# A change to a kernel

A Trainium2 kernel in Tile. Each change is traced through the code before it is run; then its result is given, and at the end why.

## The inputs

From the reference program:

~~~python
D_MODEL = 1024
BATCH = 1
SEQ = 256
DEPTH = 2
N_MIXERS = 3
GDN_DK = 128
GDN_DV = 128
GDN_HEADS = D_MODEL // GDN_DK
GDN_CONV = 4
GDN_CHUNK = 64
GDN_QK = GDN_HEADS * GDN_DK
GDN_V = GDN_HEADS * GDN_DV
GDN_IN = 2 * GDN_QK + 2 * GDN_V + 2 * GDN_HEADS
MOBA_DH = 128
MOBA_HEADS = D_MODEL // MOBA_DH
MOBA_BLOCK = 256
MOBA_TOPK = 3
MOBA_QBLOCK = 16
ROPE_THETA = 500000.0
ROPE_DIMS = MOBA_DH // 4
RET_DK = 256
RET_DV = 512
RET_HEADS = D_MODEL // RET_DK
RET_CHUNK = 128
XPOS_BASE = 10000.0
D_FF = ((8 * D_MODEL + 3 * 256 - 1) // (3 * 256)) * 256
DEEPNORM_ALPHA = (2 * DEPTH) ** 0.25
DEEPNORM_BETA = (8 * DEPTH) ** -0.25
LN_EPS = 1e-5
NORM_EPS = 1e-6
NEG_INF = -1e30
F32 = jnp.float32
kernel_name = 'hybrid_gdn_moba_retention_deepnorm'
_drawn_inputs = setup_inputs
def setup_inputs(seed: int = 0) -> dict:
    key = jax.random.key(seed)
    ks = jax.random.split(key, 24)
    n_a = len(range(0, DEPTH, N_MIXERS))
    n_b = len(range(1, DEPTH, N_MIXERS))
    n_c = len(range(2, DEPTH, N_MIXERS))
    def dense(k, shape, fan_in, gain=1.0):
        return jax.random.normal(k, shape, F32) * (gain * fan_in ** -0.5)
    def gain(k, shape):
        return 1.0 + 0.02 * jax.random.normal(k, shape, F32)
    x = jax.random.normal(ks[0], (BATCH, SEQ, D_MODEL), F32)
    a_w_in = dense(ks[1], (n_a, D_MODEL, GDN_IN), D_MODEL)
    a_conv = dense(ks[2], (n_a, GDN_CONV, 2 * GDN_QK + GDN_V), GDN_CONV)
    a_a_log = jnp.log(jax.random.uniform(ks[3], (n_a, GDN_HEADS), F32, 1.0, 16.0))
    dt = jnp.exp(jax.random.uniform(ks[4], (n_a, GDN_HEADS), F32, math.log(1e-3), math.log(1e-1)))
    a_dt_bias = dt + jnp.log(-jnp.expm1(-dt))
    a_norm_g = gain(ks[5], (n_a, GDN_DV))
    a_w_out = dense(ks[6], (n_a, GDN_V, D_MODEL), GDN_V, DEEPNORM_BETA)
    b_w_qkv = dense(ks[7], (n_b, D_MODEL, 3 * MOBA_HEADS * MOBA_DH), D_MODEL)
    b_w_out = dense(ks[8], (n_b, MOBA_HEADS * MOBA_DH, D_MODEL), MOBA_HEADS * MOBA_DH, DEEPNORM_BETA)
    c_w_in = dense(ks[9], (n_c, D_MODEL, 2 * RET_HEADS * RET_DK + 2 * RET_HEADS * RET_DV), D_MODEL)
    c_gn_g = gain(ks[10], (n_c, RET_HEADS * RET_DV))
    c_w_out = dense(ks[11], (n_c, RET_HEADS * RET_DV, D_MODEL), RET_HEADS * RET_DV, DEEPNORM_BETA)
    f_w13 = dense(ks[12], (DEPTH, D_MODEL, 2 * D_FF), D_MODEL)
    f_w2 = dense(ks[13], (DEPTH, D_FF, D_MODEL), D_FF, DEEPNORM_BETA)
    ln1_g = gain(ks[14], (DEPTH, D_MODEL))
    ln1_b = 0.02 * jax.random.normal(ks[15], (DEPTH, D_MODEL), F32)
    ln2_g = gain(ks[16], (DEPTH, D_MODEL))
    ln2_b = 0.02 * jax.random.normal(ks[17], (DEPTH, D_MODEL), F32)
    return {'x': x, 'a_w_in': a_w_in, 'a_conv': a_conv, 'a_a_log': a_a_log, 'a_dt_bias': a_dt_bias,
            'a_norm_g': a_norm_g, 'a_w_out': a_w_out, 'b_w_qkv': b_w_qkv, 'b_w_out': b_w_out,
            'c_w_in': c_w_in, 'c_gn_g': c_gn_g, 'c_w_out': c_w_out, 'f_w13': f_w13, 'f_w2': f_w2,
            'ln1_g': ln1_g, 'ln1_b': ln1_b, 'ln2_g': ln2_g, 'ln2_b': ln2_b}
def setup_inputs(seed=0):
    import zlib
    import numpy as np
    out = dict(_drawn_inputs(seed))
    spreads = {}
    factors = {'a_norm_g': 21.988}
    for name, (base, spread) in spreads.items():
        noise = np.random.default_rng([zlib.crc32(name.encode()), seed]).standard_normal(out[name].shape)
        drawn = base * np.exp(spread * noise) if base else spread * noise
        out[name] = jnp.asarray(drawn.astype(out[name].dtype))
    for name, factor in factors.items():
        out[name] = (out[name] * factor).astype(out[name].dtype)
    return out
~~~

## The kernel

This version passes the check below. Parts that the changes do not touch are left out, as marked.

~~~python
import math
from contextlib import ExitStack
import numpy as np
import concourse.bass as bass
import concourse.tile as tile
from concourse import mybir
from concourse._compat import with_exitstack
F32 = mybir.dt.float32
F32R = mybir.dt.float32r
AF = mybir.ActivationFunctionType
OP = mybir.AluOpType
AX = mybir.AxisListType
P = 128
D = 1024
SEQ = 256
NT = SEQ // P
KT = D // P
H = 8
HC = 2 * H
DFF = 2816
NFF = DFF // P
ALPHA = 4.0 ** 0.25
SCALE = 128.0 ** -0.5
NEG = -1e30
WCOLS = 2048
NB8 = 9
DEBUG = True
NT2 = 6
NRAW = 3
# ... lines 30 to 37 stand in the diff
    nc = tc.nc
    cst = ctx.enter_context(tc.tile_pool(name="cst", bufs=1))
    wp = ctx.enter_context(tc.tile_pool(name="wp", bufs=1))
    big = ctx.enter_context(tc.tile_pool(name="big", bufs=1))
    wk = ctx.enter_context(tc.tile_pool(name="wk", bufs=2))
    psum = ctx.enter_context(tc.tile_pool(name="psum", bufs=1, space=bass.MemoryType.PSUM))
    dram = ctx.enter_context(tc.tile_pool(name="dram", bufs=1, space=bass.MemoryType.DRAM))
    ctx.enter_context(tc.manual_schedule())
    def b8(name, shape, dtype=F32):
        return big.tile(shape, dtype, tag="b8", name=name, bufs=NB8)
    def t2(name, shape=(P, 512)):
        return wk.tile(list(shape), F32, tag="t2", name=name, bufs=NT2)
    def bank(tag, name):
        return psum.tile([P, 512], F32, tag=tag, name=name, bufs=4)
    def quad(tag, name):
        return bank(tag, name).rearrange("p (a b) -> p a b", a=4)
    def act(out_, in_, func=AF.Copy, **kw):
        nc.scalar.activation(out_, in_, func, **kw)
    def tt(out_, a, b, op):
        nc.vector.tensor_tensor(out_, a, b, op=op)
    def stt(out_, a, s, b, op0, op1, **kw):
        nc.vector.scalar_tensor_tensor(out_, a, s, b, op0=op0, op1=op1, **kw)
    def split(hi, lo, src):
        act(hi, src)
        tt(lo, src, hi.bitcast(F32), OP.subtract)
    class Stream:
# ... lines 64 to 69 stand in the diff
            self.raw[i] = wp.tile([P, WCOLS], F32, tag="raw", name=f"raw{i}", bufs=NRAW)
            nc.sync.dma_start(self.raw[i], wst[i])
        def first(self, s):
            if s == 0:
                self.loaded = 1
# ... lines 75 to 103 stand in the diff
                del self.hi[self.freed], self.lo[self.freed]
                self.freed += 1
    ws = Stream()
    threads = []
    def spawn(gen, wait=0):
        threads.append([gen, wait])
    ticks = [0]
    def DBG(*a):
        if DEBUG:
# ... lines 113 to 119 stand in the diff
                try:
                    t[1] += next(t[0])
                except StopIteration:
                    threads.remove(t)
                    break
    done = set()
    def until(*names):
        n = 0
        while not done.issuperset(names):
            tick()
            n += 1
        if n:
            DBG(f"until {names}: {n} idle ticks")
    def drain():
        while threads:
            tick()
    def proj_w(ps, chunk, f, nf):
        w = nf * P
        hi, lo = (c.rearrange("p (k c) -> p k c", c=w) for c in chunk)
        c = slice(f * P, (f + 1) * P)
        n = 0
        for k in range(KT):
# ... lines 142 to 148 stand in the diff
        n = 0
        for j, ch in enumerate(chunks):
            hi, lo = (c.rearrange("p (k c) -> p k c", c=512) for c in ch)
            for k in range(4):
# ... lines 153 to 160 stand in the diff
        oh, ol = ot
        for n in range(2):
            c = slice(n * 512, (n + 1) * 512)
# ... lines 164 to 170 stand in the diff
            lnt[row] = load_gb(row), b8(f"h{row}", [P, 2, D]), b8(f"y{row}", [P, 2, D])
        gb, hnew, yy = lnt[row]
# ... lines 173 to 217 stand in the diff
                            bass.AP(tensor=lnp.tensor, offset=lnp.offset + 2 * row * D, ap=[[0, P], [1, 2 * D]]))
        return gb
    def new_acc(name):
        return [[bank("A", f"{name}{t}{n}") for n in range(2)] for t in range(2)]
    xraw = b8("xraw", [P, KT, SEQ])
    for s in range(4):
        nc.sync.dma_start(xraw[:, 2 * s:2 * s + 2], xT[:, 2 * s:2 * s + 2])
        ws.first(s)
    wg = cst.tile([P, KT, 16], F32, name="wg")
    nc.sync.dma_start(wg, wgate)
    ws.load()
    al = cst.tile([P, 2, H], F32, name="al")
    nc.sync.dma_start(al[:, 0], bass.AP(tensor=alog.tensor, offset=alog.offset, ap=[[0, P], [1, H]]))
    nc.sync.dma_start(al[:, 1], bass.AP(tensor=dtb.tensor, offset=dtb.offset, ap=[[0, P], [1, H]]))
    cw = cst.tile([P, 24, 4], F32, name="cw")
    nc.sync.dma_start(cw, conv)
    ws.load()
    ng = cst.tile([P, 1], F32, name="ng")
    nc.sync.dma_start(ng, normg)
    rp = cst.tile([32, 2, SEQ], F32, name="rp")
    nc.sync.dma_start(rp, rope)
    gbT = cst.tile([P, 4, 2, KT], F32, name="gbT")
    nc.sync.dma_start(gbT, lnpT)
    ones = cst.tile([P, P], F32, name="ones")
    nc.gpsimd.memset(ones, 1.0)
    ident = cst.tile([P, P], F32, name="ident")
    nc.gpsimd.affine_select(ident, ones, pattern=[[-1, P]], compare_op=OP.is_equal, fill=0.0, base=0,
                            channel_multiplier=1)
    upper = cst.tile([P, P], F32, name="upper")
    nc.gpsimd.affine_select(upper, ones, pattern=[[1, P]], compare_op=OP.is_ge, fill=0.0, base=0,
                            channel_multiplier=-1)
    cmask = cst.tile([P, 2 * P], F32, name="cmask")
    nc.gpsimd.memset(cmask, 0.0)
    nc.gpsimd.affine_select(cmask[:, P:], cmask[:, P:], pattern=[[-1, P]], compare_op=OP.is_ge, fill=NEG,
                            base=0, channel_multiplier=1)
    m16T = cst.tile([P, P], F32, name="m16T")
    nc.gpsimd.memset(m16T, 0.0)
    for b in range(4):
        nc.gpsimd.memset(m16T[32 * b:32 * b + 16, 32 * b + 16:32 * b + 32], 1.0)
# ... lines 257 to 269 stand in the diff
    e2f = e2.rearrange("p h c -> p (h c)")
    bB = cst.tile([P, 16], F32, name="bB")
    big_t = {}
    X = b8("X", [P, HC, P])
    V = b8("V", [P, HC, P])
    xB = cst.tile([P, 16, 16], F32, name="xB")
    def gates():
        pg = bank("A", "pgate")
        for k in range(KT):
# ... lines 279 to 285 stand in the diff
        nc.tensor.transpose(pg2[:, 128:256], m16T, ident)
        nc.vector.tensor_copy(mask16, pg2[:, 128:256])
        ba = cst.tile([P, 2, H, 2], F32, name="ba")
        nc.vector.tensor_copy(ba, pg2[:, :32].rearrange("p (c s h) -> p s h c", c=2, s=2))
        gt = cst.tile([P, 5, H, 2], F32, name="gt")
        act(gt[:, 0], ba[:, 0], AF.Exp, scale=-1.0)
        xa = gt[:, 1]
        tt(xa, ba[:, 1], al[:, 1, :, None].to_broadcast([P, H, 2]), OP.add)
        act(gt[:, 2], xa, AF.Abs)
        act(gt[:, 2], gt[:, 2], AF.Exp, scale=-1.0)
        ea = cst.tile([P, H], F32, name="ea")
        act(ea, al[:, 0], AF.Exp)
        nc.vector.tensor_scalar(gt[:, 0], gt[:, 0], 1.0, None, op0=OP.add)
        nc.vector.reciprocal(beta, gt[:, 0])
        nc.vector.tensor_scalar(gt[:, 3], gt[:, 2], 2.0, None, op0=OP.add)
        nc.vector.reciprocal(gt[:, 3], gt[:, 3])
        tt(gt[:, 2], gt[:, 2], gt[:, 3], OP.mult)
        tt(gt[:, 3], gt[:, 2], gt[:, 2], OP.mult)
        nc.vector.tensor_scalar(gt[:, 4], gt[:, 3], 1.0 / 15, 1.0 / 13, op0=OP.mult, op1=OP.add)
        for m in (11, 9, 7, 5, 3, 1):
            tt(gt[:, 4], gt[:, 4], gt[:, 3], OP.mult)
            nc.vector.tensor_scalar(gt[:, 4], gt[:, 4], 1.0 / m, None, op0=OP.add)
        stt(gt[:, 4], gt[:, 4], 2.0, gt[:, 2], OP.mult, OP.mult)
# ... lines 309 to 315 stand in the diff
        nc.tensor.matmul(pc[:, 16:32], ones, ggf, start=True, stop=True)
        nc.vector.tensor_copy(gc, pc[:, 0:16].rearrange("p (h c) -> p h c", c=2))
# ... lines 318 to 324 stand in the diff
        nc.vector.tensor_copy(stT, pst[:32, :P])
        d1 = dram.tile([32, P], F32, name="d1")
        nc.gpsimd.dma_start(d1, stT)
        grow = big_t["grow"] = b8("grow", [P, HC, P])
        nc.gpsimd.dma_start(grow.rearrange("p a b -> p (a b)"),
                            bass.AP(tensor=d1.tensor, offset=d1.offset + 16 * P, ap=[[0, P], [1, HC * P]]))
        for b in range(8):
            nc.gpsimd.dma_start(bB[16 * b:16 * b + 16], bass.AP(tensor=d1.tensor, offset=d1.offset + 16 * b,
                                                               ap=[[P, 16], [1, 16]]))
        dT = big_t["dT"] = b8("dT", [P, HC, P])
        gcb = gc.rearrange("p h c -> p (h c)")[:, :, None]
# ... lines 336 to 342 stand in the diff
        for t in (X, V, xB):
            nc.gpsimd.memset(t, 0.0)
    def conv_silu(dst, ps, ft0, name):
# ... lines 346 to 356 stand in the diff
            nc.tensor.transpose(ps[:, i], src[:, i // 2, (i % 2) * P:(i % 2 + 1) * P], ident)
        return ps
    def sumsq(ps, ss, j, name):
        for i in range(4):
            sq = wk.tile([P, P], F32, tag="sq", name=f"sq{name}{i}")
            act(sq, ps[:, i], AF.Square, accum_out=ss[:, 4 * j + i:4 * j + i + 1])
    kT = b8("kT", [P, H, SEQ])
    ssk = cst.tile([P, HC], F32, name="ssk")
    ssq = cst.tile([P, HC], F32, name="ssq")
    nk = cst.tile([P, HC], F32, name="nk")
    eq = cst.tile([P, HC], F32, name="eq")
# ... lines 368 to 392 stand in the diff
            spawn(inverse(), 5)
    def inverse():
        DBG("inverse")
        gdT = big_t["gdT"]
        nc.vector.tensor_scalar(nk, ssk, 1e-6, None, op0=OP.add)
        nc.gpsimd.tensor_tensor(nk, nk, phalf, op=OP.pow)
        done.add("nk")
# ... lines 400 to 406 stand in the diff
        nc.vector.tensor_scalar(cB[:, 0], diag, 1e-6, None, op0=OP.add)
        nc.vector.reciprocal(cB[:, 0], cB[:, 0])
        tt(cB[:, 0], cB[:, 0], bB, OP.mult)
        nc.vector.tensor_scalar(cB[:, 1], cB[:, 0], -1.0, None, op0=OP.mult)
        tt(gB, gB, cB[:, 1, None, :].to_broadcast([P, 16, 16]), OP.mult)
        nc.vector.tensor_copy(xB.rearrange("p a b -> p (a b)")[:, 0:256:17], cB[:, 0])
        tB = cst.tile([P, 256], F32, name="tB")
        for i in range(1, 16):
# ... lines 415 to 421 stand in the diff
        dX = dram.tile([8, HC, 16, 16], F32, name="dX")
        dXT = dram.tile([8, HC, 16, 16], F32, name="dXT")
# ... lines 424 to 472 stand in the diff
            nc.tensor.matmul(ps[:, i], lhs[:, i], rhs[:, i], start=True, stop=True)
        return ps
    def queries(j, ps):
        if j == 0:
# ... lines 477 to 492 stand in the diff
            nc.vector.tensor_scalar(eq, ssq, 1e-6, 128.0 * 1e-6, op0=OP.add, op1=OP.mult)
    def values(j, ps):
# ... lines 495 to 505 stand in the diff
    ms = cst.tile([P, 3, 2, H], F32, name="ms")
    eqv = eq.rearrange("p (h c) -> p c h", c=2)
    oT = {}
    def core(G):
        hs = slice(4 * G, 4 * G + 4)
        Vv, Av, nvv = (t.rearrange("p (h c) t -> p c h t", c=2) for t in (V, big_t["aT"], big_t["nv"]))
        k1, q1 = kT[:, hs, P:], big_t["qT"][:, hs, P:]
        if "oc" not in big_t:
            big_t["oc"] = b8("oc", [P, 2, D])
        oc = big_t["oc"]
        def sb(name, ps):
            t = t2(f"{name}{G}", (P, 4, P))
            act(t, ps)
# ... lines 519 to 550 stand in the diff
            oT["oTh"] = b8("oTh", [P, KT, SEQ], F32R)
# ... lines 552 to 572 stand in the diff
    ci = 0
    for which in (keys, queries, values):
        for j in range(4):
            ch = ws.get(ci)
            ps = bank("P", f"pc{ci}").rearrange("p (a b) -> p a b", a=2)
            for f in range(2):
                proj_w(ps[:, f], ch, f, 2)
                if ci == 0 and f == 0:
                    spawn(gates())
            ws.free()
            ci += 1
            spawn(which(j, ps))
    for G in range(2):
        ch = [ws.get(ci + i) for i in range(2)]
        for t in range(2):
            pz = bank("P", f"pz{G}{t}")
            proj_x(pz, ch, t)
            spawn(gate_out(G, t, pz))
        ws.free(2)
        ci += 2
    xres = b8("xres", [P, 2, D])
# ... lines 594 to 608 stand in the diff
        hts = {}
        def ht(f):
            if f // 4 not in hts:
                hts[f // 4] = b8(f"ht{li}_{f}", [P, 2, 4, SEQ], F32R)
            t = hts[f // 4]
            return t[:, 0, f % 4], t[:, 1, f % 4]
# ... lines 615 to 636 stand in the diff
        for t in range(2):
            until(("x", 2 * li, t))
            pg = bank("P", f"pg{li}{t}")
            proj_x(pg, [ws.get(ci), ws.get(ci + 1)], t)
            if t == 1:
                ws.free(2)
            pu = bank("P", f"pu{li}{t}")
            proj_x(pu, [ws.get(ci + 2), ws.get(ci + 3)], t)
            spawn(first(t, pg, pu))
        ws.free(2)
        ci += 4
        acc = new_acc(f"acc{li}")
        def ff(f):
            nonlocal ci
            ch = ws.get(ci)
            ps = bank("P", f"pf{li}{f}").rearrange("p (a b) -> p a b", a=2)
            for j in range(2):
                proj_w(ps[:, j], ch, j, 2)
            ws.free()
            ci += 1
            spawn(act_mul(f, ps))
        for p in range(7):
            ff(4 + 2 * p)
            ff(5 + 2 * p)
            ch = ws.get(ci)
            for k in range(2):
                for t in range(2):
                    until((f"ht{li}", t, 2 * p + k))
                    acc_out(acc, ht(2 * p + k), ch, k, t, p == 0 and k == 0, False)
            ws.free()
            ci += 1
        for f in range(18, 22):
            ff(f)
        for t in range(2):
            for f in range(14, 22):
                until((f"ht{li}", t, f))
                acc_out(acc, ht(f), ws.get(ci + (f - 14) // 2), f % 2, t, False, f == 21)
                if t == 1 and f % 2 == 1:
# ... lines 675 to 681 stand in the diff
        for G in range(2):
            until(("x", 1, t))
            pv = bank("P", f"pv{t}{G}")
            proj_x(pv, [ws.get(ci + 2 * G), ws.get(ci + 2 * G + 1)], t)
            act(vv[:, t, 512 * G:512 * G + 512], pv)
            if t == 1:
                ws.free(2)
    ci += 4
    aTh = b8("aTh", [P, KT, SEQ], F32R)
    aTl = b8("aTl", [P, KT, SEQ], F32R)
    def attention(h, ps):
        w = b8(f"at{h}", [P, 4, 512])
        qk, sw = (w[:, i].rearrange("p (a b) -> p a b", a=2) for i in range(2))
# ... lines 695 to 731 stand in the diff
        ch = ws.get(ci)
        ps = bank("P", f"pqk{h}").rearrange("p (a b) -> p a b", a=2)
        for j in range(2):
            proj_w(ps[:, j], ch, j, 2)
# ... lines 736 to 742 stand in the diff
    k = w.shape[0] // P
    return w[:, c0:c0 + cols].reshape(k, P, cols).transpose(1, 0, 2).reshape(P, k * cols)
def _weights(i):
    w = i["a_w_in"][0]
    ch = []
    for base in (1024, 0, 2048):
        ch += [_kchunk(w, base + 256 * j, 256) for j in range(4)]
    for g in range(2):
        ch += [_kchunk(w[512 * s:512 * s + 512], 3072 + 512 * g, 512) for s in range(2)]
    ch += [_kchunk(i["a_w_out"][0][256 * j:256 * j + 256], 0, D) for j in range(4)]
# ... lines 753 to 767 left out
    ch += ffn(0)
    w = i["b_w_qkv"][0]
    for g in range(2):
        ch += [_kchunk(w[512 * s:512 * s + 512], 2048 + 512 * g, 512) for s in range(2)]
    for h in range(H):
        ch.append(_kchunk(np.concatenate([w[:, h * P:(h + 1) * P], w[:, D + h * P:D + (h + 1) * P]], 1), 0, 256))
    ch += [_kchunk(i["b_w_out"][0][256 * j:256 * j + 256], 0, D) for j in range(4)]
    ch += ffn(1)
    return np.ascontiguousarray(np.stack(ch))
# ... lines 777 to 782 left out
def kernel(**inputs):
    import concourse.bacc as bacc
    from concourse.bass_utils import run_bass_kernel_spmd
# ... lines 786 to 788 left out
    arrays = {
        "xT": x.T.reshape(KT, P, SEQ).transpose(1, 0, 2),
        "xtok": x.reshape(2, P, D).transpose(1, 0, 2),
        "wst": _weights(i),
        "wgate": i["a_w_in"][0][:, 4096:].reshape(KT, P, 16).transpose(1, 0, 2),
# ... lines 794 to 798 left out
        "lnpT": lnp.reshape(4, 2, KT, P).transpose(3, 0, 1, 2),
# ... lines 800 to 809 left out
~~~

## The check

Each version is built for the chip and then run in the instruction-level simulator with its race detector on. The run must end, and the outputs must be finite and agree with the reference within bounds. A version can fail by a data race, a semaphore race, a deadlock, NaN or inf, wrong values, a read of memory that it has not written, or a refusal by the build. The simulator fills memory that was never written with NaN and refuses most reads of bytes that still belong to an earlier tile. Tile gives a tile its slot at its first write; tiles of one tag take their slots in the order in which the code first writes them, while other ready work may be reordered; a deadlock over slots is found when the kernel is built.

## Change 1, to the kernel above

~~~diff
--- before.py
+++ after.py
@@ -30,8 +30,7 @@
 NHL = 4
 NPIECE = 4
 NCHUNK = 102
-LN_W0 = 3
-LN_W1 = 3
+LEAD = 2.5
 @with_exitstack
 def trunk_kernel(ctx: ExitStack, tc: tile.TileContext, xT, xtok, wst, wgate, conv, alog, dtb,
                  normg, lnp, lnpT, rope, out):
@@ -64,6 +63,7 @@
         def __init__(self):
             self.raw, self.hi, self.lo = {}, {}, {}
             self.loaded = self.piece = self.freed = 0
+            self.late, self.odd = None, False
         def load(self):
             i = self.loaded
             self.loaded += 1
@@ -75,29 +75,37 @@
                 self.raw[0] = wp.tile([P, WCOLS], F32, tag="raw", name="raw0", bufs=NRAW)
             c = slice(s * WCOLS // 4, (s + 1) * WCOLS // 4)
             nc.sync.dma_start(self.raw[0][:, c], wst[0, :, c])
-        def step(self, n):
-            while n:
-                i, s = divmod(self.piece, NPIECE)
-                if i >= NCHUNK or i >= self.freed + NHL:
-                    return
-                while self.loaded < NCHUNK and self.loaded <= i:
-                    self.load()
-                if s == 0:
-                    self.hi[i] = wp.tile([P, WCOLS], F32R, tag="hi", name=f"hi{i}", bufs=NHL)
-                    self.lo[i] = wp.tile([P, WCOLS], F32R, tag="lo", name=f"lo{i}", bufs=NHL)
-                w = WCOLS // NPIECE
-                c = slice(s * w, (s + 1) * w)
-                split(self.hi[i][:, c], self.lo[i][:, c], self.raw[i][:, c])
-                self.piece += 1
-                n -= 1
-                if s == NPIECE - 1:
-                    del self.raw[i]
-                    while self.loaded < NCHUNK and self.loaded <= i + NRAW:
-                        self.load()
+        def flush(self):
+            if self.late:
+                lo, raw, hi = self.late
+                tt(lo, raw, hi.bitcast(F32), OP.subtract)
+                self.late = None
+        def piece1(self):
+            i, s = divmod(self.piece, NPIECE)
+            if i >= NCHUNK or i >= self.freed + NHL:
+                return self.flush()
+            if s == 0:
+                self.hi[i] = wp.tile([P, WCOLS], F32R, tag="hi", name=f"hi{i}", bufs=NHL)
+                self.lo[i] = wp.tile([P, WCOLS], F32R, tag="lo", name=f"lo{i}", bufs=NHL)
+            w = WCOLS // NPIECE
+            c = slice(s * w, (s + 1) * w)
+            act(self.hi[i][:, c], self.raw[i][:, c])
+            self.flush()
+            self.late = self.lo[i][:, c], self.raw[i][:, c], self.hi[i][:, c]
+            self.piece += 1
+            if s == 0 and self.loaded < NCHUNK and self.loaded < i + NRAW:
+                self.load()
+        def tick(self):
+            self.odd = not self.odd
+            if self.odd or self.piece < (self.freed + LEAD) * NPIECE:
+                self.piece1()
         def get(self, i):
             while self.piece < (i + 1) * NPIECE:
                 assert i < self.freed + NHL, (i, self.freed)
-                self.step(1)
+                DBG("late chunk", i)
+                self.piece1()
+            if self.piece == (i + 1) * NPIECE:
+                self.flush()
             return self.hi[i], self.lo[i]
         def free(self, n=1):
             for _ in range(n):
@@ -113,7 +121,7 @@
             print(ticks[0], *a)
     def tick():
         ticks[0] += 1
-        ws.step(1)
+        ws.tick()
         for t in list(threads):
             t[1] -= 1
             while t[1] <= 0:
@@ -142,7 +150,7 @@
             for a, b in ((hi, xTh), (hi, xTl), (lo, xTh)):
                 nc.tensor.matmul(ps, a[:, k, c], b[:, k], start=(n == 0), stop=(n == 3 * KT - 1))
                 n += 1
-            if k % 4 == 3:
+            if k % 2 == 1:
                 tick()
     def proj_x(ps, chunks, t):
         ts = slice(t * P, (t + 1) * P)
@@ -153,8 +161,7 @@
                 for a, b in ((xTh, hi), (xTl, hi), (xTh, lo)):
                     nc.tensor.matmul(ps, a[:, 4 * j + k, ts], b[:, k], start=(n == 0), stop=(n == 3 * KT - 1))
                     n += 1
-                if k % 2 == 1:
-                    tick()
+                tick()
     def acc_out(acc, ot, chunk, k, t, first, last):
         ts = slice(t * P, (t + 1) * P)
         hi, lo = (c.rearrange("p (k c) -> p k c", c=D) for c in chunk)
@@ -164,7 +171,7 @@
             nc.tensor.matmul(acc[t][n], oh[:, ts], hi[:, k, c], start=first, stop=False)
             nc.tensor.matmul(acc[t][n], ol[:, ts], hi[:, k, c], start=False, stop=False)
             nc.tensor.matmul(acc[t][n], oh[:, ts], lo[:, k, c], start=False, stop=last)
-        tick()
+            tick()
     lnt = {}
     def layer_norm(t, acc, hres, row, outp=None):
         if t == 0:
@@ -173,45 +180,52 @@
         y = yy[:, t]
         mv = wk.tile([P, 8], F32, tag="lnmv", name=f"lnmv{row}{t}", bufs=4)
         st = wk.tile([P, 2, 6], F32, tag="lnst", name=f"lnst{row}{t}", bufs=2)
-        for n in range(2):
-            c = slice(n * 512, (n + 1) * 512)
+        halves = [slice(0, 512), slice(512, 1024)]
+        for n, c in enumerate(halves):
             stt(y[:, c], (lnt[hres][1] if hres in lnt else xres)[:, t, c], ALPHA, acc[t][n], OP.mult, OP.add)
             nc.vector.bn_stats(st[:, n], y[:, c])
         nc.vector.bn_aggr(mv[:, 0:2], st)
         nc.vector.tensor_scalar(mv[:, 2:3], mv[:, 1:2], 1e-5, None, op0=OP.add)
         nc.gpsimd.tensor_tensor(mv[:, 3:4], mv[:, 2:3], nhalf[:, 0:1], op=OP.pow)
         if outp is not None:
-            for n in range(2):
-                c = slice(n * 512, (n + 1) * 512)
+            for c in halves:
                 stt(y[:, c], y[:, c], mv[:, 0:1], gb[:, 0, c], OP.subtract, OP.mult)
-            for n in range(2):
-                c = slice(n * 512, (n + 1) * 512)
+            for c in halves:
                 stt(hnew[:, t, c], y[:, c], mv[:, 3:4], gb[:, 1, c], OP.mult, OP.add)
                 nc.sync.dma_start(outp[t * P:(t + 1) * P, c], hnew[:, t, c])
             return
+        nc.gpsimd.tensor_tensor(mv[:, 4:5], mv[:, 0:1], mv[:, 3:4], op=OP.mult)
+        nc.gpsimd.tensor_tensor(mv[:, 5:6], mv[:, 4:5], minus1, op=OP.mult)
         ts = slice(t * P, (t + 1) * P)
-        stt(mv[:, 4:5], mv[:, 0:1], -1.0, mv[:, 3:4], OP.mult, OP.mult)
-        yield LN_W0
+        yield 7
+        for c in halves:
+            act(y[:, c], y[:, c], AF.Identity, scale=mv[:, 3:4], bias=mv[:, 5:6])
+        yield 2
+        ps, xf = {}, {}
         for n in range(2):
-            c = slice(n * 512, (n + 1) * 512)
-            act(y[:, c], y[:, c], AF.Identity, scale=mv[:, 3:4], bias=mv[:, 4:5])
-        yield LN_W1
+            ps[n] = quad("P", f"lnT{row}{t}{n}")
+            for j in range(4):
+                nc.tensor.transpose(ps[n][:, j], y[:, n * 512 + j * P:n * 512 + (j + 1) * P], ident)
+            yield 1
         for n in range(2):
-            ps = quad("P", f"lnT{row}{t}{n}")
-            for j in range(4):
-                nc.tensor.transpose(ps[:, j], y[:, n * 512 + j * P:n * 512 + (j + 1) * P], ident)
-            xf = t2(f"lnx{row}{t}{n}").rearrange("p (a b) -> p a b", a=4)
+            xf[n] = t2(f"lnx{row}{t}{n}").rearrange("p (a b) -> p a b", a=4)
             for j in range(4):
                 k = 4 * n + j
                 g, b = gbT[:, row, 0, k:k + 1], gbT[:, row, 1, k:k + 1]
                 if j % 2:
-                    act(xf[:, j], ps[:, j], AF.Identity, scale=g, bias=b)
+                    act(xf[n][:, j], ps[n][:, j], AF.Identity, scale=g, bias=b)
                 else:
-                    nc.vector.tensor_scalar(xf[:, j], ps[:, j], g, b, op0=OP.mult, op1=OP.add)
-            split(xTh[:, 4 * n:4 * n + 4, ts], xTl[:, 4 * n:4 * n + 4, ts], xf)
-        done.add(("x", row, t))
+                    nc.vector.tensor_scalar(xf[n][:, j], ps[n][:, j], g, b, op0=OP.mult, op1=OP.add)
+        yield 1
+        for n in range(2):
+            act(xTh[:, 4 * n:4 * n + 4, ts], xf[n])
+        yield 1
+        for n in range(2):
+            c = slice(4 * n, 4 * n + 4)
+            tt(xTl[:, c, ts], xf[n], xTh[:, c, ts].bitcast(F32), OP.subtract)
         nc.gpsimd.tensor_tensor(hnew[:, t], y, gb[:, 0], op=OP.mult)
         nc.gpsimd.tensor_tensor(hnew[:, t], hnew[:, t], gb[:, 1], op=OP.add)
+        done.add(("x", row, t))
     def load_gb(row):
         gb = b8(f"gb{row}", [P, 2, D])
         nc.scalar.dma_start(gb.rearrange("p a b -> p (a b)"),
@@ -257,13 +271,15 @@
     mask16 = cst.tile([P, P], F32, name="mask16")
     phalf = cst.tile([P, HC], F32, name="phalf")
     nc.gpsimd.memset(phalf, 0.5)
+    minus1 = cst.tile([P, 1], F32, name="minus1")
+    nc.gpsimd.memset(minus1, -1.0)
     nhalf = cst.tile([P, HC], F32, name="nhalf")
     nc.gpsimd.memset(nhalf, -0.5)
     xTh = big.tile([P, KT, SEQ], F32R, tag="xTh", name="xTh", bufs=1)
     xTl = big.tile([P, KT, SEQ], F32R, tag="xTl", name="xTl", bufs=1)
     for s in range(4):
         split(xTh[:, 2 * s:2 * s + 2], xTl[:, 2 * s:2 * s + 2], xraw[:, 2 * s:2 * s + 2])
-        ws.step(1)
+        ws.piece1()
     stage = cst.tile([P, 2, H, 2], F32, name="stage")
     beta, gc = stage[:, 0], stage[:, 1]
     e2 = cst.tile([P, H, 2], F32, name="e2")
@@ -279,7 +295,7 @@
             nc.tensor.matmul(pg[:16, :SEQ], wg[:, k], xraw[:, k], start=(k == 0), stop=(k == KT - 1))
         gsb = cst.tile([16, SEQ], F32, name="gsb")
         nc.vector.tensor_copy(gsb, pg[:16, :SEQ])
-        yield 1
+        yield 2
         pg2 = bank("A", "pgate2")
         for c in range(2):
             nc.tensor.transpose(pg2[:, 16 * c:16 * c + 16], gsb[:, c * P:(c + 1) * P], ident[:16, :16])
@@ -309,7 +325,7 @@
         stt(gt[:, 4], xa, 0.0, gt[:, 4], OP.max, OP.add)
         gg = cst.tile([P, H, 2], F32, name="gg")
         stt(gg, gt[:, 4], -1.0, ea[:, :, None].to_broadcast([P, H, 2]), OP.mult, OP.mult)
-        yield 5
+        yield 10
         ggf = gg.rearrange("p h c -> p (h c)")
         pc = bank("A", "pcum")
         nc.tensor.matmul(pc[:, 0:16], upper, ggf, start=True, stop=True)
@@ -318,7 +334,7 @@
         tt(e2, pc[:, 16:32].rearrange("p (h c) -> p h c", c=2), gc, OP.subtract)
         act(e2, e2, AF.Exp)
         done.add("e2")
-        yield 1
+        yield 2
         pst = bank("A", "pstage")
         nc.tensor.transpose(pst[:32, :P], stage.rearrange("p a h c -> p (a h c)"), ident)
         stT = cst.tile([32, P], F32, name="stT")
@@ -336,7 +352,7 @@
         nc.gpsimd.tensor_tensor(dT, grow, gcb.to_broadcast([P, HC, P]), op=OP.subtract)
         nc.gpsimd.affine_select(dT, dT, pattern=[[0, HC], [1, P]], compare_op=OP.is_ge, fill=NEG, base=0,
                                 channel_multiplier=-1)
-        yield 7
+        yield 16
         act(dT, dT, AF.Exp)
         act(grow, grow, AF.Exp)
         done.add("decay")
@@ -346,11 +362,18 @@
         y = t2(f"cy{name}", (P, 2, SEQ))
         for f in range(2):
             act(y[:, f], ps[:, f], AF.Copy, scale=cw[:, ft0 + f, 3:4])
+        yield 2
         for f in range(2):
             w = cw[:, ft0 + f]
             for s in (1, 2, 3):
                 stt(y[:, f, s:], ps[:, f, :SEQ - s], w[:, 3 - s:4 - s], y[:, f, s:], OP.mult, OP.add)
+            yield 2
+        yield 1
         act(dst, y, AF.Silu)
+        yield 2
+    def wait(*names):
+        while not done.issuperset(names):
+            yield 1
     def to_tokens(src, name):
         ps = quad("A", f"pt{name}")
         for i in range(4):
@@ -368,25 +391,27 @@
     kd0 = cst.tile([P, H, P], F32, name="kd0")
     dG = dram.tile([8, HC, 16, 16], F32, name="dG")
     def keys(j, ps):
-        conv_silu(kT[:, 2 * j:2 * j + 2], ps, 8 + 2 * j, f"k{j}")
-        yield 4
-        while "e2" not in done:
-            yield 1
+        yield from conv_silu(kT[:, 2 * j:2 * j + 2], ps, 8 + 2 * j, f"k{j}")
+        yield from wait("e2")
         pt = to_tokens(kT[:, 2 * j:2 * j + 2], f"k{j}")
+        yield 2
         sumsq(pt, ssk, j, f"k{j}")
         for i in range(2):
             act(kd0[:, 2 * j + i], pt[:, 2 * i], scale=e2f[:, 4 * j + 2 * i:4 * j + 2 * i + 1])
-        while "decay" not in done:
-            yield 1
+        yield from wait("decay")
         if j == 0:
             big_t["gdT"] = b8("gdT", [P, HC, P])
         pg = quad("A", f"gram{j}")
         for i in range(4):
             kc = kT[:, 2 * j + i // 2, (i % 2) * P:(i % 2 + 1) * P]
             nc.tensor.matmul(pg[:, i], kc, kc, start=True, stop=True)
+        yield 2
         gdT = big_t["gdT"]
         tt(gdT[:, 4 * j:4 * j + 4], pg, big_t["dT"][:, 4 * j:4 * j + 4], OP.mult)
+        done.add(("gd", j))
         if j == 3:
+            yield from wait(("gd", 0), ("gd", 1), ("gd", 2))
+            yield 1
             for b in range(8):
                 q = nc.gpsimd if b % 2 else nc.sync
                 q.dma_start(dG[b].rearrange("a j i -> j a i"), gdT[16 * b:16 * b + 16, :, 16 * b:16 * b + 16])
@@ -400,7 +425,7 @@
         gB = cst.tile([P, 16, 16], F32, name="gB")
         nc.sync.dma_start(gB.rearrange("p a b -> p (a b)"),
                           bass.AP(tensor=dG.tensor, offset=dG.offset, ap=[[256, P], [1, 256]]))
-        yield 3
+        yield 6
         xBT = cst.tile([P, 16, 16], F32, name="xBT")
         cB = cst.tile([P, 2, 16], F32, name="cB")
         diag = gB.rearrange("p a b -> p (a b)")[:, 0:256:17]
@@ -415,7 +440,7 @@
             t3 = tB[:, :i * i].rearrange("p (a b) -> p a b", a=i)
             tt(t3, xB[:, :i, :i].rearrange("p j c -> p c j"), gB[:, None, :i, i].to_broadcast([P, i, i]), OP.mult)
             nc.vector.tensor_reduce(xB[:, i, :i], t3, axis=AX.X, op=OP.add)
-            if i % 4 == 3:
+            if i % 2 == 1:
                 yield 1
         nc.vector.tensor_copy(xBT, xB.rearrange("p a b -> p b a"))
         yield 1
@@ -424,49 +449,56 @@
         for q, d, s in ((nc.sync, dX, xB), (nc.gpsimd, dXT, xBT)):
             q.dma_start(bass.AP(tensor=d.tensor, offset=d.offset, ap=[[256, P], [1, 256]]),
                         s.rearrange("p a b -> p (a b)"))
-        yield 2
+        yield 4
         for q, d, dst in ((nc.sync, dX, X), (nc.gpsimd, dXT, V)):
             for b in range(8):
                 r = slice(16 * b, 16 * b + 16)
                 q.dma_start(dst[r, :, r], d[b].rearrange("a i c -> i a c"))
-        yield 4
+        yield 7
         DBG("doubling")
         for lv in (16, 32, 64):
-            ys = {}
-            yield 1
-            for j in range(4):
-                s = slice(4 * j, 4 * j + 4)
-                py = mm4("A", f"py{lv}{j}", gdT[:, s], X[:, s])
-                ys[j] = t2(f"ys{lv}{j}", (P, 4, P))
-                if lv == 16:
-                    tt(ys[j], py, mask16[:, None, :].to_broadcast([P, 4, P]), OP.mult)
-                else:
-                    act(ys[j], py)
-            yield 1
-            for j in range(4):
-                s = slice(4 * j, 4 * j + 4)
-                if lv == 64:
-                    pz = mm4("A", f"pz{lv}{j}", ys[j], V[:, s])
-                    act(V[0:64, s, 64:128], pz[0:64, :, 64:128], scale=-1.0)
-                else:
-                    pz = mm4("A", f"pz{lv}{j}", V[:, s], ys[j])
+            ys, pz = {}, {}
+            for h in range(2):
+                py = {}
+                for j in (2 * h, 2 * h + 1):
+                    sl = slice(4 * j, 4 * j + 4)
+                    py[j] = mm4("A", f"py{lv}{j}", gdT[:, sl], X[:, sl])
+                yield 1
+                for j in py:
+                    ys[j] = t2(f"ys{lv}{j}", (P, 4, P))
                     if lv == 16:
-                        tt(X[:, s], X[:, s], pz, OP.subtract)
+                        tt(ys[j], py[j], mask16[:, None, :].to_broadcast([P, 4, P]), OP.mult)
+                    else:
+                        act(ys[j], py[j])
+            for h in range(2):
+                for j in (2 * h, 2 * h + 1):
+                    sl = slice(4 * j, 4 * j + 4)
+                    pz[j] = mm4("A", f"pz{lv}{j}", *((ys[j], V[:, sl]) if lv == 64 else (V[:, sl], ys[j])))
+                yield 1
+                for j in (2 * h, 2 * h + 1):
+                    sl = slice(4 * j, 4 * j + 4)
+                    if lv == 64:
+                        act(V[0:64, sl, 64:128], pz[j][0:64, :, 64:128], scale=-1.0)
+                    elif lv == 16:
+                        tt(X[:, sl], X[:, sl], pz[j], OP.subtract)
                     else:
                         for b in (0, 64):
-                            nc.vector.tensor_scalar(X[b + 32:b + 64, s, b:b + 32], pz[b + 32:b + 64, :, b:b + 32],
-                                                    -1.0, None, op0=OP.mult)
+                            nc.vector.tensor_scalar(X[b + 32:b + 64, sl, b:b + 32],
+                                                    pz[j][b + 32:b + 64, :, b:b + 32], -1.0, None, op0=OP.mult)
+            yield 1
             if lv == 64:
                 break
-            yield 1
-            for j in range(4):
-                s = slice(4 * j, 4 * j + 4)
-                pv = quad("A", f"pv{lv}{j}")
-                for i in range(4):
-                    nc.tensor.transpose(pv[:, i], X[:, 4 * j + i], ident)
-                act(V[:, s], pv)
-        spawn(core(0), 2)
-        spawn(core(1), 3)
+            for h in range(2):
+                pv = {}
+                for j in (2 * h, 2 * h + 1):
+                    pv[j] = quad("A", f"pv{lv}{j}")
+                    for i in range(4):
+                        nc.tensor.transpose(pv[j][:, i], X[:, 4 * j + i], ident)
+                yield 1
+                for j in pv:
+                    act(V[:, 4 * j:4 * j + 4], pv[j])
+        spawn(core(0), 1)
+        spawn(core(1), 2)
     def mm4(tag, name, lhs, rhs):
         ps = quad(tag, name)
         for i in range(4):
@@ -477,16 +509,17 @@
             big_t["qT"] = b8("qT", [P, H, SEQ])
             big_t["aT"] = b8("aT", [P, HC, P])
         qT, aT, dT, grow = (big_t[n] for n in ("qT", "aT", "dT", "grow"))
-        conv_silu(qT[:, 2 * j:2 * j + 2], ps, 2 * j, f"q{j}")
-        yield 4
-        sumsq(to_tokens(qT[:, 2 * j:2 * j + 2], f"q{j}"), ssq, j, f"q{j}")
+        yield from conv_silu(qT[:, 2 * j:2 * j + 2], ps, 2 * j, f"q{j}")
+        pt = to_tokens(qT[:, 2 * j:2 * j + 2], f"q{j}")
         pa = quad("A", f"pa{j}")
         for i in range(4):
             c = slice((i % 2) * P, (i % 2 + 1) * P)
             nc.tensor.matmul(pa[:, i], kT[:, 2 * j + i // 2, c], qT[:, 2 * j + i // 2, c], start=True, stop=True)
+        yield 2
+        sumsq(pt, ssq, j, f"q{j}")
         tt(aT[:, 4 * j:4 * j + 4], pa, dT[:, 4 * j:4 * j + 4], OP.mult)
         if j == 3:
-            yield 1
+            yield 2
             g1 = grow.rearrange("p (h c) t -> p h c t", c=2)[:, :, 1]
             nc.gpsimd.tensor_tensor(kT[:, :, P:], kT[:, :, P:], g1, op=OP.mult)
             nc.gpsimd.tensor_tensor(qT[:, :, P:], qT[:, :, P:], g1, op=OP.mult)
@@ -495,11 +528,10 @@
         if j == 0:
             big_t["nv"] = b8("nv", [P, HC, P])
         vt = t2(f"vt{j}", (P, 2, SEQ))
-        conv_silu(vt, ps, 16 + 2 * j, f"v{j}")
-        yield 4
-        while "nk" not in done:
-            yield 1
+        yield from conv_silu(vt, ps, 16 + 2 * j, f"v{j}")
+        yield from wait("nk")
         pt = to_tokens(vt, f"v{j}")
+        yield 2
         for i in range(4):
             act(big_t["nv"][:, 4 * j + i], pt[:, i], scale=nk[:, 4 * j + i:4 * j + i + 1])
         done.add(("nv", j))
@@ -519,32 +551,41 @@
             return t
         def fin(c, ps):
             o = oc[:, c, 512 * G:512 * G + 512].rearrange("p (h d) -> p h d", h=4)
-            nc.vector.tensor_copy(o, ps)
+            act(o, ps)
             for i in range(4):
                 sq = wk.tile([P, P], F32, tag="sq", name=f"so{G}{c}{i}")
                 act(sq, o[:, i], AF.Square, accum_out=ms[:, 0, c, 4 * G + i:4 * G + i + 1])
+            yield 3
             stt(ms[:, 1, c, hs], ms[:, 0, c, hs], 1.0 / 128, eqv[:, c, hs], OP.mult, OP.add)
             nc.gpsimd.tensor_tensor(ms[:, 2, c, hs], ms[:, 1, c, hs], nhalf[:, :4], op=OP.pow)
-        while not done.issuperset((("nv", 2 * G), ("nv", 2 * G + 1))):
-            yield 1
+        yield from wait(("nv", 2 * G), ("nv", 2 * G + 1))
         DBG("core", G)
-        u0 = sb("u0", mm4("A", f"pu0{G}", Vv[:, 0, hs], nvv[:, 0, hs]))
-        yield 2
-        s1 = sb("s1", mm4("A", f"ps1{G}", kd0[:, hs], u0))
+        pu = mm4("A", f"pu0{G}", Vv[:, 0, hs], nvv[:, 0, hs])
+        yield 1
+        u0 = sb("u0", pu)
+        yield 2
+        ps1 = mm4("A", f"ps1{G}", kd0[:, hs], u0)
         po0 = mm4("A", f"po0{G}", Av[:, 0, hs], u0)
+        yield 1
+        s1 = sb("s1", ps1)
+        spawn(fin(0, po0), 1)
         yield 2
         pk = mm4("A", f"pk{G}", k1, s1)
+        yield 1
         r1 = t2(f"r1{G}", (P, 4, P))
         tt(r1, nvv[:, 1, hs], pk, OP.subtract)
-        fin(0, po0)
-        yield 2
-        u1 = sb("u1", mm4("A", f"pu1{G}", Vv[:, 1, hs], r1))
+        yield 2
+        pu = mm4("A", f"pu1{G}", Vv[:, 1, hs], r1)
+        yield 1
+        u1 = sb("u1", pu)
         yield 2
         po = quad("A", f"po1{G}")
         for i in range(4):
             nc.tensor.matmul(po[:, i], q1[:, i], s1[:, i], start=True, stop=False)
             nc.tensor.matmul(po[:, i], Av[:, 1, 4 * G + i], u1[:, i], start=False, stop=True)
-        fin(1, po)
+        yield 2
+        yield from fin(1, po)
+        yield 4
         done.add(f"core{G}")
     def gate_out(G, t, pz):
         if "oTh" not in oT:
@@ -552,21 +593,22 @@
             oT["oTl"] = b8("oTl", [P, KT, SEQ], F32R)
         sz = t2(f"sz{G}{t}")
         act(sz, pz, AF.Silu)
-        while f"core{G}" not in done:
-            yield 1
+        yield from wait(f"core{G}")
         yield 1
         oc = big_t["oc"]
         for i in range(4):
             h = 4 * G + i
             o = oc[:, t, h * P:(h + 1) * P]
             stt(o, o, ms[:, 2, t, h:h + 1], sz[:, i * P:(i + 1) * P], OP.mult, OP.mult)
-        yield 1
+        yield 3
         po = quad("P", f"poT{G}{t}")
         for i in range(4):
             nc.tensor.transpose(po[:, i], oc[:, t, (4 * G + i) * P:(4 * G + i + 1) * P], ident)
+        yield 1
         ts = slice(t * P, (t + 1) * P)
         oh = oT["oTh"][:, 4 * G:4 * G + 4, ts]
         act(oh, po, scale=ng[:, 0:1])
+        yield 1
         stt(oT["oTl"][:, 4 * G:4 * G + 4, ts], po, ng[:, 0:1], oh.bitcast(F32), OP.mult, OP.subtract)
         for i in range(4):
             done.add(("wo", t, 4 * G + i))
@@ -594,15 +636,19 @@
     nc.sync.dma_start(xres, xtok)
     def out_proj_norm(ot, hres, row, order, name):
         nonlocal ci
-        acc = new_acc(name)
-        for t in range(2):
-            for k in order:
-                until((name, t, k))
-                ch = ws.get(ci + k // 2)
-                acc_out(acc, (ot[0][:, k], ot[1][:, k]), ch, k % 2, t, k == order[0], k == order[-1])
-                if t == 1 and k % 2 == 1:
+        acc = {}
+        for t, k in order:
+            until((name, t, k))
+            if t not in acc:
+                acc[t] = [bank("A", f"{name}{t}{n}") for n in range(2)]
+            ch = ws.get(ci + k // 2)
+            acc_out(acc, (ot[0][:, k], ot[1][:, k]), ch, k % 2, t, k == 0, k == KT - 1)
+            if t == 1 and k % 2 == 1 and k < KT - 1:
+                while ws.freed < ci + k // 2 + 1 and (0, k) in order[:order.index((t, k))]:
                     ws.free()
-            spawn(layer_norm(t, acc, hres, row))
+            if k == KT - 1:
+                spawn(layer_norm(t, acc, hres, row))
+        ws.free(ci + 4 - ws.freed)
         ci += 4
     def ffn(li, hres, row, outp=None):
         nonlocal ci
@@ -615,22 +661,29 @@
         def first(t, pg, pu):
             sg = t2(f"sg{li}{t}")
             act(sg, pg, AF.Silu)
-            yield 1
+            yield 2
             tt(sg, sg, pu, OP.mult)
-            yield 2
+            yield 3
             ps = quad("P", f"pt{li}{t}")
             for j in range(4):
                 nc.tensor.transpose(ps[:, j], sg[:, j * P:(j + 1) * P], ident)
             ts = slice(t * P, (t + 1) * P)
-            split(hts[0][:, 0, :, ts], hts[0][:, 1, :, ts], ps)
+            yield 1
+            act(hts[0][:, 0, :, ts], ps)
+            yield 1
+            tt(hts[0][:, 1, :, ts], ps, hts[0][:, 0, :, ts].bitcast(F32), OP.subtract)
             for j in range(4):
                 done.add((f"ht{li}", t, j))
         def act_mul(f, ps):
             sg = t2(f"sgw{li}{f}", (P, SEQ))
             act(sg, ps[:, 0], AF.Silu)
+            yield 1
             tt(sg, sg, ps[:, 1], OP.mult)
+            yield 2
+            hh, hl = ht(f)
+            act(hh, sg)
             yield 1
-            split(*ht(f), sg)
+            tt(hl, sg, hh.bitcast(F32), OP.subtract)
             for t in range(2):
                 done.add((f"ht{li}", t, f))
         ht(0)
@@ -675,7 +728,7 @@
                     ws.free()
             spawn(layer_norm(t, acc, hres, row, outp=outp))
         ci += 4
-    out_proj_norm((oT["oTh"], oT["oTl"]), None, 0, list(range(KT)), "wo")
+    out_proj_norm((oT["oTh"], oT["oTl"]), None, 0, [(t, k) for t in range(2) for k in range(KT)], "wo")
     ffn(0, 0, 1)
     vv = b8("vv", [P, 2, D])
     for t in range(2):
@@ -695,37 +748,46 @@
         sw = sw[0:32]
         pm, pT = w[:, 2, :384], w[:, 3, :384]
         act(qk, ps)
+        yield 1
         nc.sync.dma_start(sw[0:16], qk[16:32])
         nc.sync.dma_start(sw[16:32], qk[0:16])
         tt(qk[0:32], qk[0:32], rp[:, 0, None, :].to_broadcast([32, 2, SEQ]), OP.mult)
-        yield 4
+        yield 5
         tt(sw, sw, rp[:, 1, None, :].to_broadcast([32, 2, SEQ]), OP.mult)
         tt(qk[0:32], qk[0:32], sw, OP.add)
         yield 3
-        sc = bank("A", f"sc{h}")
+        tag = "A" if h < 5 else "P"
+        sc = bank(tag, f"sc{h}")
         nc.tensor.matmul(sc[:, 0:128], qk[:, 0, 0:P], qk[:, 1, 0:P], start=True, stop=True)
         nc.tensor.matmul(sc[:, 128:384], qk[:, 0, P:], qk[:, 1], start=True, stop=True)
+        yield 1
         mx = wk.tile([P, 8], F32, tag="mx", name=f"mx{h}", bufs=4)
-        for n, (c, m) in enumerate(((slice(0, 128), cmask[:, P:]), (slice(128, 384), cmask))):
+        parts = slice(0, 128), slice(128, 384)
+        for n, (c, m) in enumerate(zip(parts, (cmask[:, P:], cmask))):
             nc.vector.tensor_tensor_reduce(pm[:, c], sc[:, c], m, 1.0, 0.0, OP.add, OP.max, mx[:, n:n + 1])
         nc.vector.tensor_scalar(mx[:, 2:4], mx[:, 0:2], -SCALE, None, op0=OP.mult)
-        for n, c in enumerate((slice(0, 128), slice(128, 384))):
+        yield 2
+        for n, c in enumerate(parts):
             act(pm[:, c], pm[:, c], AF.Exp, bias=mx[:, 2 + n:3 + n], scale=SCALE, accum_out=mx[:, 4 + n:5 + n])
         yield 2
         nc.vector.reciprocal(mx[:, 6:8], mx[:, 4:6])
-        for n, c in enumerate((slice(0, 128), slice(128, 384))):
+        for n, c in enumerate(parts):
             nc.vector.tensor_scalar(pm[:, c], pm[:, c], mx[:, 6 + n:7 + n], None, op0=OP.mult)
         yield 2
-        pt = bank("A", f"pT{h}")
+        pt = bank(tag, f"pT{h}")
         for i in range(3):
             nc.tensor.transpose(pt[:, i * P:(i + 1) * P], pm[:, i * P:(i + 1) * P], ident)
+        yield 1
         act(pT, pt[:, :384])
         yield 2
-        po = bank("A", f"po{h}")
+        po = bank(tag, f"po{h}")
         hd = slice(h * P, (h + 1) * P)
         nc.tensor.matmul(po[:, :256], vv[:, 0, hd], pT[:, 0:256], start=True, stop=False)
         nc.tensor.matmul(po[:, 128:256], vv[:, 1, hd], pT[:, 256:384], start=False, stop=True)
-        split(aTh[:, h], aTl[:, h], po[:, :256])
+        yield 1
+        act(aTh[:, h], po[:, :256])
+        yield 1
+        tt(aTl[:, h], po[:, :256], aTh[:, h].bitcast(F32), OP.subtract)
         for t in range(2):
             done.add(("bo", t, h))
     for h in range(H):
@@ -736,7 +798,7 @@
         ws.free()
         ci += 1
         spawn(attention(h, ps))
-    out_proj_norm((aTh, aTl), 1, 2, list(range(KT)), "bo")
+    out_proj_norm((aTh, aTl), 1, 2, [(0, k) for k in range(7)] + [(1, 0), (0, 7)] + [(1, k) for k in range(1, KT)], "bo")
     ffn(1, 2, 3, outp=out)
     drain()
 def _kchunk(w, c0, cols):
~~~

### Trace

1. The hunks, in order.
 - Constants: `LN_W0`, `LN_W1` go and `LEAD = 2.5` arrives.
 - `Stream`: `step` becomes `flush`, `piece1`, `tick`; the low-part subtraction lags one piece (tags raw 3, hi/lo 4).
 - `tick`, `proj_w`, `proj_x`, `acc_out`: about twice as many ticks.
 - `layer_norm`: bias through gpsimd and `minus1`, more yields, `done.add` last.
 - `gates`, `conv_silu`, `keys`, `inverse`, `queries`, `values`, `core`, `gate_out`: new yields, pairwise use of tag A, `("gd", j)`.
 - `out_proj_norm`: `(t, k)` order, accumulators made per t.
 - `first`, `act_mul`: splits in two parts.
 - `attention`: yields, tag P for h of 5 and above.

2. Does a removed name survive? `ws.step` is called in `tick` and after the xT split; both are changed. `LN_W0/1` were used only in `layer_norm`, in lines that are removed.

3. Is every raw chunk loaded before `act(self.hi[i][:, c], self.raw[i][:, c])`? `first` sets loaded=1 and two `ws.load()` make 3. At i=0, s=0, 3 < 3 is false. At i=1, 3 < 4 loads raw3; at i=2, 4 < 5 loads raw4. On entry to chunk i, loaded is i+2 for i≥1, so raw i exists. At the end loaded stops at 102, and chunk 101 is loaded during chunk 99.

4. Raw3 takes raw0's slot. Is raw0's last reader already in the code order? The subtraction of (0,3) is issued by the flush in `get(0)`, before the first tick; piece (1,0) then does act, `self.flush()`, and only then load. The last read precedes the new tile's first write.

5. Can a matmul read a `lo` piece that is still late? `get(i)` brings piece to 4(i+1) and flushes on equality. If piece is larger, the later `piece1` already flushed it. If the stream is blocked by `freed + NHL`, `piece1` returns the flush. A freed chunk was obtained before, so no late write lands in a freed tile.

6. Do the chunks fit four slots in the new order? In "wo" and "bo" freed equals ci at entry, and get(ci+3) satisfies the assert. For "bo", (1,1) frees ci after (0,0), (0,1), (1,0), (1,1); (1,3) and (1,5) free the next two; `ws.free(ci + 4 - ws.freed)` frees one. (0,7) uses ci+3, still held. The start flag goes with k == 0 and stop with k == 7 for each t, in separate banks; the bits that a start clears belong to its own bank, as the Trainium skill's PSUM page states.

7. Accumulators take two A banks at (0,0) and two at (1,0) in "bo". Are heads still on A? A head costs 8 ticks. Attention yields sum to 21: sc at +9, pT at +16, po at +19, end at +21. With head 0 spawned at 0, head 4 ends at 53 and head 7 is spawned at 56. Heads 5 to 7 use P, with short overlapping lives plus one `pqk`, at most four. All four A slots are free.

8. The early phase on A. Gates spawns at tick 4: e2 at 16, decay at 34. Keys spawn at 8, 16, 24, 32, so tokens come at 17, 25, 33, 41. At 34, pt2, gram0 and gram1 are live, three banks. At 35 pt2 is read before gram2 begins, still three. Grams 0 and 1 are read at 36. No fourth-slot cycle appears.

9. Is gdT complete before the dG DMA? `wait(("gd", 0), ("gd", 1), ("gd", 2))` precedes it, and j=3 has done its own part. Inverse starts at 51 and doubling at 77.

10. Doubling: py0,1 at 77, read at 78 before py2,3 begin; pz0,1 at 79, read at 80 before pz2,3. Two banks, plus one values pt. X slices are updated only after all py of the level are issued, and V is rewritten only after that level's pz of the same slice.

11. Tag t2, six slots. At 79 inverse holds ys0..3 beside the values y: five; its pz0,1 matmuls are then issued, reading ys0,1. Values then writes vt. The count stays at six or less. Level 32 (ys 85 to 87) meets y1 of 81 to 87; level 64 (92 to 94) meets y2 of 89 to 95. In core and gate_out: near 118, sz00, sz01, s1 and u1 of G=1, four; sz10 at 120 makes five.

12. Core: with nv0,1 done at 91, core0 runs from 98. po0 is read by the spawned `fin` at 103, which ends at 106; core0 is done at 119. Core1 waits for nv3 (107), its `fin(0)` ends near 116 and it is done near 129. So gate_out reads ms after both writers. At 111, A holds po, ps1, po0: three. `eq` comes from queries(3) near 77, before any use. The gpsimd scaling of kT at about 75 to 77 follows every gram and pa and precedes k1.

13. Tag b8, nine slots. xraw, X, V, kT, grow, dT, gdT, qT, aT make nine; nv takes xraw's slot after gates. oc is first written at 103, past the last read of dT and grow near 77. oTh, oTl and xres fit beside V, kT, qT, aT, nv, oc: nine, with X and gdT finished. In attention, h1, vv, aTh, aTl and three `at` tiles are seven.

14. Tag P around layer_norm 0 into ffn. With T the spawn of t=1, pg0 runs T to T+8 and pu0 from T+8. lnT0 comes at T+9 and lnT1 at T+10, making four, exactly the limit; both are read at T+11. pg1 begins at T+16 with only pg0 and pu0 unread. The transposed pt follows at T+21 with room.

15. layer_norm arithmetic: mv4 = mean·rstd, mv5 = −mv4, so Identity gives (y−mean)·rstd. `minus1` is a [P,1] SBUF tile, memset before use, and gpsimd touches only SBUF. `("x", row, t)` is added after xTl and hnew are issued, so readers of either follow.

16. act_mul and first: `done` follows the low-part write. In attention it follows aTl. The psum reads `ps[:, 1]` and `po[:, :256]` are issued before four later tiles of their tag. `fin` copies on ScalarE, which the Trainium skill allows to read PSUM.

17. Weighing: no fault was followed to a failure. The riskiest new access is the late `tt(lo, raw, hi...)` against reuse of the raw slot and the matmuls; it is closed by `self.flush()` before `self.load()` and by the flush in `get`. Among the tightest counts is P at T+10, four of four. The remaining risk is a slot count in an unusual tick alignment. The forecast is that this version passes.

Verdict before the run: it passes the check (chance of passing: 85 in 100).

### Result

The version passed the check.

## Why change 1 passed

A near version deadlocked:

~~~text
DeadlockException: Deadlock detected!
Tile po7_4943 (needed by I-4944, InstMatmult from kernel.py::782) is waiting for a slot of tag 'A' of pool 'psum' (bufs=4); all of that tag's slots are held by bo00_4820, bo01_4821, bo10_4822, bo11_4823.
Tile raw72_5029 (needed by I-5030, InstDMACopy from kernel.py::71) is waiting for a slot of tag 'raw' of pool 'wp' (bufs=3); all of that tag's slots are held by raw69_4808, raw70_4880, raw71_4984.
If the tiles on a line above must be live at the same time, raise bufs= for their tag or give some of them another tag.
  line 865, in kernel: with tile.TileContext(nc) as tc:
~~~

From that version to this one:

~~~diff
--- before.py
+++ after.py
@@ -637,7 +637,9 @@
     def out_proj_norm(ot, hres, row, order, name):
         nonlocal ci
-        acc = new_acc(name)
+        acc = {}
         for t, k in order:
             until((name, t, k))
+            if t not in acc:
+                acc[t] = [bank("A", f"{name}{t}{n}") for n in range(2)]
             ch = ws.get(ci + k // 2)
             acc_out(acc, (ot[0][:, k], ot[1][:, k]), ch, k % 2, t, k == 0, k == KT - 1)
@@ -755,5 +757,6 @@
         tt(qk[0:32], qk[0:32], sw, OP.add)
         yield 3
-        sc = bank("A", f"sc{h}")
+        tag = "A" if h < 5 else "P"
+        sc = bank(tag, f"sc{h}")
         nc.tensor.matmul(sc[:, 0:128], qk[:, 0, 0:P], qk[:, 1, 0:P], start=True, stop=True)
         nc.tensor.matmul(sc[:, 128:384], qk[:, 0, P:], qk[:, 1], start=True, stop=True)
@@ -772,5 +775,5 @@
             nc.vector.tensor_scalar(pm[:, c], pm[:, c], mx[:, 6 + n:7 + n], None, op0=OP.mult)
         yield 2
-        pt = bank("A", f"pT{h}")
+        pt = bank(tag, f"pT{h}")
         for i in range(3):
             nc.tensor.transpose(pt[:, i * P:(i + 1) * P], pm[:, i * P:(i + 1) * P], ident)
@@ -778,5 +781,5 @@
         act(pT, pt[:, :384])
         yield 2
-        po = bank("A", f"po{h}")
+        po = bank(tag, f"po{h}")
         hd = slice(h * P, (h + 1) * P)
         nc.tensor.matmul(po[:, :256], vv[:, 0, hd], pT[:, 0:256], start=True, stop=False)
~~~

The weak place is `out_proj_norm` for "bo" while head 7 is still running. Its order is `[(0, k) for k in range(7)] + [(1, 0), (0, 7)] + ...`, so all four accumulators on tag A (bufs=4) are first written before `until((name, 0, 7))` is met. They stay live through their k = 7 matmul, until `layer_norm` reads them.

Head 7 is spawned at 56 on the trace's clock, and its `po` comes at 75. With `(0, 6)` waiting for head 6 at 69, `(1, 0)` starts near 71. So `po7` needs its bank after the accumulators took theirs. In the near version it was `bank("A", f"po{h}")`. The message shows the cycle: po7 waits for tag A, held by bo00, bo01, bo10, bo11. bo00 and bo01 need `aTh[:, 7]`, which comes from po7.

Here `tag = "A" if h < 5 else "P"` puts heads 5 to 7 on P. Heads 0 to 4 end by 53, before 56. The raw72 line is likely a consequence: weight chunks held behind the stalled matmuls.

The lazy `acc[t]` is likely inert alone, since a slot is taken at first write, not at creation (not run). The deciding rule, a slot held from first write with tags written in code order, comes from the stated Tile behaviour and the message.

On a chip. No chip run of this version is shown, and a pass in the simulator leaves that open.

The trace in hindsight. The forecast was right. Step 7 decided it: 8 ticks per head, 21 ticks of attention yields, head 4 ending at 53 against a start at 56, and heads 5 to 7 on P. These recount correctly, though it did not spell out the cycle that the tag prevents.

Step 12 is false in "core0 runs from 98": the spawn at tick 96 with wait 1 runs at 97. So `fin` reads po0 at 102, not "103", and ends at 105, not "106"; core0 is done at 118, not "119". "At 111, A holds po, ps1, po0: three" is also false: core0's `fin` reads po at 111 before core1 writes ps1 and po0, leaving two. Step 13's "first written at 103" should be 102. Step 11 is false in "sz10 at 120 makes five": gate_out(1, 0) is spawned at 120 and writes sz10 at 121, after sz00 and sz01 were read at 119 and s1 and u1 at 120. None changes a verdict. The pass shows that the tiles of steps 8, 11, 13 and 14 fit their slots; it does not confirm each count.

To carry over. When an accumulation order is interleaved so that more accumulators open before the last producer finishes, list the tiles that producer still has to write on the same tag. Count slots from first write, and check that those tiles have a slot or another tag.
